# A change to a kernel

A Trainium2 kernel in Tile. Each change is traced through the code before it is run; then its result is given, and at the end why.

## The inputs

From the reference program:

~~~python
D_MODEL = 1024
BATCH = 1
SEQ = 128
DEPTH = 1
DEC_BATCH = 1
DEC_SEQ = 2048
PAST_LEN = 128
GRID_W = 64
D_MIX = D_MODEL
D_A = D_MIX // 2
D_B = D_MIX - D_A
H_A = 4
DK = D_A // H_A
DV = D_A // H_A
G_B = 4
C_B = D_B // G_B
CHUNK_MLP = 128
ROWS_PER_CHUNK = CHUNK_MLP // GRID_W
DN_CHUNK = 64
CONV_W = 3
D_FF = 4 * D_MODEL
N_MOD = 6
PROJ = 4 * D_A + 4 * H_A + 2 * D_B
EPS = 1e-6
kernel_name = 'hybrid_deltanet_gmlp_dit_step'
_drawn_inputs = setup_inputs
def setup_inputs(seed: int = 0) -> dict:
    key = jax.random.key(seed)
    ks = jax.random.split(key, 24)
    f32 = jnp.float32
    nrm = lambda k, shape, s: jax.random.normal(k, shape, f32) * s
    x_prompt = nrm(ks[0], (BATCH, SEQ, D_MODEL), 1.0)
    x_sample = nrm(ks[1], (DEC_BATCH, DEC_SEQ, D_MODEL), 1.0)
    state_delta = nrm(ks[2], (DEC_BATCH, DEPTH, 2, H_A, DK, DV), 0.2)
    c = nrm(ks[3], (DEC_BATCH, D_MODEL), 1.0)
    c_ctx = nrm(ks[4], (D_MODEL,), 1.0)
    w_mod = nrm(ks[5], (DEPTH, D_MODEL, N_MOD * D_MODEL), 0.5 * D_MODEL ** -0.5)
    b_mod = nrm(ks[6], (DEPTH, N_MOD * D_MODEL), 0.02)
    norm_mix = 1.0 + nrm(ks[7], (DEPTH, D_MODEL), 0.02)
    w_in = nrm(ks[8], (DEPTH, D_MODEL, PROJ), D_MODEL ** -0.5)
    conv_qkv = nrm(ks[9], (DEPTH, CONV_W, 3 * D_A), CONV_W ** -0.5)
    a_log = jnp.log(jax.random.uniform(ks[10], (DEPTH, 2, H_A), f32, 1.0, 16.0))
    dt = jnp.exp(jax.random.uniform(ks[11], (DEPTH, 2, H_A), f32, math.log(1e-3), math.log(1e-1)))
    dt_bias = dt + jnp.log(-jnp.expm1(-dt))
    o_norm = 1.0 + nrm(ks[12], (DEPTH, DV), 0.02)
    w_spatial = nrm(ks[13], (DEPTH, G_B, CHUNK_MLP, CHUNK_MLP), CHUNK_MLP ** -0.5)
    b_spatial = 1.0 + nrm(ks[14], (DEPTH, G_B, CHUNK_MLP), 0.02)
    w_out = nrm(ks[15], (DEPTH, D_MIX, D_MODEL), D_MIX ** -0.5)
    norm_ffn = 1.0 + nrm(ks[16], (DEPTH, D_MODEL), 0.02)
    w_ff1 = nrm(ks[17], (DEPTH, D_MODEL, D_FF), D_MODEL ** -0.5)
    w_ff2 = nrm(ks[18], (DEPTH, D_FF, D_MODEL), D_FF ** -0.5)
    norm_final = 1.0 + nrm(ks[19], (D_MODEL,), 0.02)
    return {'x_prompt': x_prompt, 'x_sample': x_sample, 'state_delta': state_delta,
            'c': c, 'c_ctx': c_ctx, 'w_mod': w_mod, 'b_mod': b_mod, 'norm_mix': norm_mix,
            'w_in': w_in, 'conv_qkv': conv_qkv, 'a_log': a_log, 'dt_bias': dt_bias,
            'o_norm': o_norm, 'w_spatial': w_spatial, 'b_spatial': b_spatial, 'w_out': w_out,
            'norm_ffn': norm_ffn, 'w_ff1': w_ff1, 'w_ff2': w_ff2, 'norm_final': norm_final}
def setup_inputs(seed=0):
    import zlib
    import numpy as np
    out = dict(_drawn_inputs(seed))
    spreads = {}
    factors = {'state_delta': 5.958,
     'o_norm': 8.0,
     'b_spatial': 8.0,
     'norm_ffn': 6.52,
     'norm_final': 2.847}
    for name, (base, spread) in spreads.items():
        noise = np.random.default_rng([zlib.crc32(name.encode()), seed]).standard_normal(out[name].shape)
        drawn = base * np.exp(spread * noise) if base else spread * noise
        out[name] = __import__('jax').numpy.asarray(drawn.astype(out[name].dtype))
    for name, factor in factors.items():
        out[name] = (out[name] * factor).astype(out[name].dtype)
    return out
~~~

## The kernel

This version passes the check below. Parts that the changes do not touch are left out, as marked.

~~~python
from contextlib import ExitStack
import concourse.bass as bass
import concourse.tile as tile
from concourse import mybir
from concourse.masks import make_identity
from concourse._compat import with_exitstack
F32 = mybir.dt.float32
F32R = mybir.dt.float32r
F16 = mybir.dt.float16
U16 = mybir.dt.uint16
BF16 = mybir.dt.bfloat16
AF = mybir.ActivationFunctionType
# ... lines 13 to 15 left out
P = 128
D = 1024
KT = D // P
# ... lines 19 to 25 left out
BLOCKS = [(0, 1, 2), (3, 4, 5), (6, 7, 8), (9, 10, 11), (12, 13, 14), (15, 16)]
def interleave(*lists):
    order = []
    for li, steps in enumerate(lists):
        n = len(steps)
        for i, s in enumerate(steps):
            order.append(((i + 0.5) / n, li, i, s))
    for _, _, _, s in sorted(order, key=lambda e: e[:3]):
# ... lines 34 to 39 left out
LATE = 0.1
EARLY = 0.13
PARTS = ((0, 2), (2, 4), (4, 6), (6, 8))
HT = 4
NV = 7
LEAD = 5
ORDER = (1, 5, 2, 6, 7, 3, 4)
# ... lines 47 to 53 stand in the diff
@with_exitstack
def hybrid_step(
    ctx: ExitStack,
    tc: tile.TileContext,
    x_prompt, x_sample, x_columns, state_delta, c_columns, v_columns, w_mod, b_mod, w_in, w_ab,
    a_log, dt_bias, w_spatialT, w_out, w_ff1, w_ff2, norm_final,
    y_prompt, y_sample, new_state,
):
    nc = tc.nc
    V, A, G, T = nc.vector, nc.scalar, nc.gpsimd, nc.tensor
    load = nc.sync.dma_start
    store = nc.sync.dma_start
# ... lines 66 to 71 left out
    def f32(ap):
        return ap.bitcast(F32)
    cp = ctx.enter_context(tc.tile_pool(name="const", bufs=1))
    edge = ctx.enter_context(tc.tile_pool(name="edge", bufs=1, side="right"))
    dp = ctx.enter_context(tc.tile_pool(name="dram", bufs=1, space=DRAM))
    mod_d = dp.tile([2, 6 * D], F32, name="mod_d")
# ... lines 78 to 90 left out
    x2_d = dp.tile([NTOK, D], F32, name="x2_d")
    h2_d = {t: dp.tile([P, KT, P], F32, name=f"h2_{t}_d") for t in range(2, NT, 2)}
    hop_d = {(g, o): dp.tile([P, 4, 2, 512], F32, name=f"hop_{g}_{o}_d") for g in range(2) for o in range(1, 8)}
    z_d = [dp.tile([4 if a else 1, P, 2, NK, P], F32, name=f"z{a}_d") for a in range(5)]
    s1_d, s2_d = ([dp.tile([4, P, NK, P], F32, name=f"s{i}{g}_d") for g in range(2)] for i in (1, 2))
    t_d = {(i, k): dp.tile([P, 512], F32, name=f"t{i}_{k}_d") for i in (5, 6, 7, 4) for k in range(NK)}
    ident = cp.tile([P, P], F32, name="ident")
    make_identity(nc, ident)
# ... lines 99 to 105 stand in the diff
    sg2 = cp.tile([P, P], F16, name="sg2")
    om = {w: cp.tile([P, P], F16, name=f"om{w}") for w in (2, 4, 8, 16, 32)}
    def make_masks(bd):
        one16 = wp.tile([P, P], F16, tag="w", name="one16")
        V.memset(one16, 1.0)
        for w in (2, 4, 8, 16, 32, 64):
            m = sg2 if w == 2 else wp.tile([P, P], F16, tag="w", name=f"bd{w}")
            m3 = m.rearrange("p (a b) -> p a b", b=w)
            o3 = one16.rearrange("p (a b) -> p a b", b=w)
            G.affine_select(out=m3, in_=o3, pattern=[[-w, P // w], [0, w]], compare_op=ALU.is_ge,
                            fill=0.0, base=0, channel_multiplier=1)
            G.affine_select(out=m3, in_=m3, pattern=[[w, P // w], [0, w]], compare_op=ALU.is_ge,
                            fill=0.0, base=w - 1, channel_multiplier=-1)
            bd[w] = m
    def join_masks(bd):
        for w in (2, 4, 8, 16, 32):
            V.tensor_tensor(out=om[w], in0=bd[2 * w], in1=bd[w], op=ALU.subtract)
        for _ in range(2):
            V.tensor_tensor(out=sg2, in0=sg2, in1=ident16, op=ALU.subtract)
    def bc4(ap):
        return ap.unsqueeze(1).to_broadcast([P, 4, P])
    rq = cp.tile([P, NT, H], F32, name="rq")
    ssq = cp.tile([P, NT, H], F32, name="ssq")
    nbeta = cp.tile([P, NT, 8], F32, name="nbeta")
    hbeta = cp.tile([P, NT, 8], F32, name="hbeta")
    gcol = cp.tile([P, NT, 8], F32, name="gcol")
    neg2 = cp.tile([P, NT, 8], F32, name="neg2")
    eglg = cp.tile([P, NT, 8], F32, name="eglg")
    egl = cp.tile([P, NT, 8], F32, name="egl")
    vec = cp.tile([P, 73], F32, name="vec")
    a1 = cp.tile([P, 2, KT], F32, name="a1")
    b1 = cp.tile([P, 2, KT], F32, name="b1")
    a2 = cp.tile([P, 2, KT], F32, name="a2")
    b2 = cp.tile([P, 2, KT], F32, name="b2")
    alog = cp.tile([P, 8], F32, name="alog")
    dtb = cp.tile([P, 8], F32, name="dtb")
    scond = cp.tile([P, KT, 2], F32, name="scond")
    smp = ctx.enter_context(tc.tile_pool(name="small", bufs=4, reuse_waits="tile"))
    wp = ctx.enter_context(tc.tile_pool(name="wp", bufs=49, reuse_waits="tile"))
    wst = ctx.enter_context(ExitStack())
    pmp = wst.enter_context(tc.tile_pool(name="pmp", bufs=1, space=PSUM, reuse_waits="tile"))
    def pm1():
        return pmp.tile([P, 512], F32, tag="pm", name="pm", bufs=2)
    def rsqrt_cols(out, ss, n, scale, eps):
        t = smp.tile([P, 72], F32, tag="rsq", name="rsq", bufs=2)
        np_ = ss.shape[0]
        V.tensor_scalar(out=t[:np_, :n], in0=ss, scalar1=scale, scalar2=eps, op0=ALU.mult, op1=ALU.add)
        G.tensor_tensor(out=out, in0=t[:np_, :n], in1=nhalf[:np_, :n], op=ALU.pow)
    sp = wst.enter_context(tc.tile_pool(name="stage", bufs=NS, reuse_waits="tile"))
    def raw_w(src, pool=None, tag="w"):
        t = (pool or wp).tile([P, 512], F32, tag=tag, name="raw")
        load(out=t, in_=src)
        return t
    def split_w(raw, pool=None, tag="w", low=V):
        h = (pool or wp).tile([P, 512], F32R, tag=tag, name="wH")
        lo = (pool or wp).tile([P, 512], F32R, tag=tag, name="wL")
        A.copy(h, raw)
        low.tensor_tensor(out=lo, in0=raw, in1=f32(h), op=ALU.subtract)
        return h, lo
    def load_split(src):
        return split_w(raw_w(src, sp, "raw"))
# ... lines 167 to 174 left out
    def wrow(row):
        t = w512("row")
        load(out=t, in_=row.to_broadcast([P, 512]))
        return t
    def mm3(ps, trip, first=True, last=True, more=False):
        n = len(trip)
        for i, (lh, ll, rh, rl) in enumerate(trip):
# ... lines 182 to 191 stand in the diff
            raw = stage() if stage else sp.tile([P, 512], F32, tag="raw", name="raw")
            load(out=raw, in_=w_mod[0, k * P : (k + 1) * P, jc * 512 : (jc + 1) * 512])
            return raw
        def f(k):
            if pair:
                if k == 0:
                    u[0], u[1] = fetch_raw(0), fetch_raw(1)
                raw = u.pop(k)
# ... lines 200 to 203 left out
            if k == 0:
                if pair:
                    u["acc"] = pair()
                else:
                    u["acc"] = [pool.tile([P, 512], F32, tag=f"acc{c}", name="acc", bufs=1) for c in range(2)]
            for c, acc in enumerate(u["acc"]):
                if k == 0:
                    V.tensor_scalar_mul(acc, raw, scond[:, k, c : c + 1])
                else:
                    V.scalar_tensor_tensor(out=acc, in0=raw, scalar=scond[:, k, c : c + 1], in1=acc,
                                           op0=ALU.mult, op1=ALU.add)
# ... lines 215 to 233 stand in the diff
        p1 = ph.enter_context(tc.tile_pool(name="p1", bufs=2, reuse_waits="tile"))
        pf = ph.enter_context(tc.tile_pool(name="p1f", bufs=2, reuse_waits="tile"))
        ppj = ph.enter_context(tc.tile_pool(name="p1pj", bufs=3, space=PSUM, reuse_waits="tile"))
        ppt = ph.enter_context(tc.tile_pool(name="p1pt", bufs=3, space=PSUM, reuse_waits="tile"))
        def pj(dt=F32):
            return ppj.tile([P, 512], dt, tag="pj", name="pj", bufs=3)
        def pt():
            return ppt.tile([P, 512], F32, tag="pt", name="pt", bufs=3)
        ones = p1.tile([P, P], F32, tag="ones", name="ones", bufs=1)
        V.memset(ones, 1.0)
        mcum = []
        for d in range(2):
            m = p1.tile([P, P], F32, tag=f"mcum{d}", name=f"mcum{d}", bufs=1)
            s = 1 if d == 0 else -1
            G.affine_select(out=m, in_=ones, pattern=[[s, P]], compare_op=ALU.is_ge, fill=0.0, base=0,
                            channel_multiplier=-s)
            mcum.append(m)
        ab = p1.tile([P, NT + 1, 16], F32, tag="ab", name="ab", bufs=1)[:, 0:NT, :]
        cvec = smp.tile([P, 16], F32, tag="c16", name="cvec")
        load(out=cvec, in_=c_columns)
        st_ = smp.tile([P, 16], F32, tag="c16", name="c16")
        A.activation(st_, cvec, AF.Tanh, scale=0.5)
        V.scalar_tensor_tensor(out=st_, in0=st_, scalar=1.0, in1=cvec, op0=ALU.add, op1=ALU.mult)
        V.tensor_scalar_mul(scond.rearrange("p k c -> p c k"), st_.rearrange("p (c k) -> p c k", c=2), 0.5)
        sc32 = p1.tile([P, KT, 32], F32, tag="sc32", name="sc32", bufs=1)
        V.memset(sc32, 0.0)
        V.tensor_copy(sc32[:, :, 0:2], scond)
        sel = p1.tile([P, 64], F32, tag="sel", name="sel", bufs=1)
        bias1 = sel[:, 32:40]
        V.tensor_copy(sel[:, 0:32], ident[:, 0:32])
        for j in range(1, 4):
            V.tensor_tensor(out=sel[:, 0:32], in0=sel[:, 0:32], in1=ident[:, 32 * j : 32 * j + 32], op=ALU.add)
        row_end = []
        def in_row(fn):
            start = len(tc.nc.cur_bb.bb.instructions)
            fn()
            made = [x for x in tc.nc.cur_bb.bb.instructions[start:] if x.engine == mybir.EngineType.PE]
            for x in made:
                if row_end:
                    tc.add_manual_dep(x, row_end[-1].name, mybir.DependencyInfo(
                        mybir.DependencyClass.NoSync, mybir.DependencyReason.DATA), reason="order")
            row_end.append(made[-1])
        def behind_row(fn):
            start = len(tc.nc.cur_bb.bb.instructions)
            got = fn()
            for x in tc.nc.cur_bb.bb.instructions[start:]:
                if x.engine in COMPUTE:
                    tc.add_manual_dep(x, row_end[-1].name, mybir.DependencyInfo(
                        mybir.DependencyClass.NoSync, mybir.DependencyReason.DATA), reason="order")
            return got
        def norm_rows(dst):
            np_ = dst.shape[0]
            junk = p1.tile([P, D], BF16, tag="junk", name="junk", bufs=1)
            ss = smp.tile([P, 1], F32, tag="ss", name="ss")
            r = smp.tile([P, 1], F32, tag="r", name="r")
            A.activation(junk[:np_, :], dst, AF.Square, accum_out=ss[:np_, :])
            rsqrt_cols(r[:np_, :], ss[:np_, :], 1, 1.0 / D, EPS)
            V.tensor_scalar_mul(dst, dst, r[:np_, :])
        abW = p1.tile([P, KT, P], F32R, tag="abW", name="abW", bufs=1)
        V.tensor_copy(abW, zcol.unsqueeze(2).to_broadcast([P, KT, P]))
        V.tensor_copy(abW[:, :, 32:34], scond)
        V.tensor_tensor(out=abW[:, :, 64:66], in0=scond, in1=f32(abW)[:, :, 32:34], op=ALU.subtract)
        def mod_load(half, c0):
            return [raw_w(w_mod[0, k * P : (k + 1) * P, c0 + half * 512 : c0 + half * 512 + 512])
                    for k in range(KT)]
        def mod_products(raws):
            pm = pm1()
            def part(k0, k1):
                for k in range(k0, k1):
                    j = 32 * (k % 4)
                    T.matmul(pm[j : j + 32, :], sc32[:, k, :], raws[k], start=k < 4, stop=k >= 4)
            return pm, part
        def mod_columns(pm, half, dst, bias, weight=None):
            row = p1.tile([P, 512], F32, tag="mrow", name="mrow", bufs=1)
            A.copy(row, pm)
            pc = pm1()
            def columns():
                for i in range(4):
                    T.matmul(pc[:, 2 * i : 2 * i + 2], row[:, i * P : (i + 1) * P], sel[:, 0:2], start=True, stop=True)
            in_row(columns)
            ks = slice(half * 4, half * 4 + 4)
            d = dst[:, :, ks]
            V.tensor_tensor(out=d, in0=pc[:, 0:8].rearrange("p (k c) -> p c k", c=2),
                            in1=bias[:, ks].unsqueeze(1).to_broadcast([P, 2, 4]), op=ALU.add)
            if weight is not None:
                V.tensor_tensor(out=d, in0=d, in1=weight[:, ks].unsqueeze(1).to_broadcast([P, 2, 4]), op=ALU.mult)
        def split_mod_steps(jc):
            u = {}
            def f(k):
                if k == 0:
                    u["ps"] = pm1()
                raw = raw_w(w_mod[0, k * P : (k + 1) * P, jc * 512 : (jc + 1) * 512], sp, "raw")
                h, lo = split_w(raw, pool=sp, tag="raw")
                T.matmul(u["ps"], abW[:, k, :], h, start=k == 0, stop=False)
                T.matmul(u["ps"], abW[:, k, :], lo, start=False, stop=k == KT - 1)
                if k == KT - 1:
                    row = p1.tile([2, 512], F32, tag="mrow", name="mrow", bufs=1)
                    load(out=row, in_=b_mod[0:1, jc * 512 : (jc + 1) * 512].to_broadcast([2, 512]))
                    V.tensor_tensor(out=row, in0=u["ps"][32:34, :], in1=row, op=ALU.add)
                    V.tensor_tensor(out=row, in0=u["ps"][64:66, :], in1=row, op=ALU.add)
                    store(out=mod_d[:, jc * 512 : (jc + 1) * 512], in_=row)
            return [lambda k=k: f(k) for k in range(KT)]
        xh = p1.tile([P, D], F32, tag="xh", name="xh", bufs=1)[0:10, :]
# ... lines 337 to 370 stand in the diff
            return raw_w(w_in[0, k * P : (k + 1) * P, gi * 512 : (gi + 1) * 512])
        W1 = {0: [], 1: [], 2: []}
        def halo_rows():
            for tab, op in ((a1, ALU.mult), (b1, ALU.add)):
                V.tensor_tensor(out=hal, in0=hal, in1=tab[:, 1, :].unsqueeze(2).to_broadcast([P, KT, 10]), op=op)
            V.tensor_copy(halH, hal)
            V.tensor_tensor(out=halL, in0=hal, in1=f32(halH), op=ALU.subtract)
        def prep_block(bi):
            tiles = BLOCKS[bi]
            n = len(tiles) * P
            if bi == 0:
# ... lines 382 to 386 left out
            xs = []
            def load_x(t):
                if bi == 0:
                    xs.append(xs0[t])
                    return
                x = p1.tile([P, D], F32, tag="x", name="x", bufs=3)
                load(out=x, in_=xrow(t))
                if t == tiles[0]:
                    xs.append(smp.tile([P, 3], F32, tag="ss3", name="xss"))
                i = t - tiles[0]
                junk = p1.tile([P, D], BF16, tag="junk", name="junk", bufs=1)
                A.activation(junk, x, AF.Square, accum_out=xs[0][:, i : i + 1])
            def columns_r():
                nt = len(tiles)
                r = smp.tile([P, 3], F32, tag="rk", name="xr")
                rsqrt_cols(r[:, :nt], xs[0][:, :nt], nt, 1.0 / D, EPS)
                diag = p1.tile([P, 3, P], F32, tag="diag", name="diag", bufs=1)
                V.tensor_tensor(out=diag[:, :nt, :], in0=ident.unsqueeze(1).to_broadcast([P, nt, P]),
                                in1=r[:, :nt].unsqueeze(2).to_broadcast([P, nt, P]), op=ALU.mult)
                xs.append(diag)
            def rows_r():
                pr = pt()
                T.matmul(pr[:, :n], ones, xs[1][:, : len(tiles), :].rearrange("p a b -> p (a b)"), start=True,
                         stop=True)
                xs[1] = p1.tile([P, 384], F32, tag="rrow", name="rrow", bufs=1)
                A.copy(xs[1][:, :n], pr[:, :n])
            pairs = []
            def load_pair(j):
                x = p1.tile([P, D], F32, tag="x", name="xT", bufs=3)
                x = x[:, : 2 * n].rearrange("p (k t) -> p k t", k=2)
                load(out=x, in_=x_columns.rearrange("(k p) t -> p k t", p=P)[:, 2 * j : 2 * j + 2, c0 - P : c0 - P + n])
                pairs.append(x)
            zc, hc = [], []
            if bi == 0:
                zc, hc = [(0, 1), (129, 131)], []
            elif bi == 5:
# ... lines 423 to 428 stand in the diff
                kL = p1.tile([P, 416], F32R, tag="h", name="kL", bufs=24)
                for c, e in zc:
                    G.tensor_copy(kH[:, c:e], zcol[:, 0 : e - c])
                    G.tensor_copy(kL[:, c:e], zcol[:, 0 : e - c])
                for col, j in hc:
# ... lines 434 to 443 stand in the diff
                                     scale=a1[:, cd, k : k + 1], bias=b1[:, cd, k : k + 1])
                    for s, o, m, _ in wide:
                        V.tensor_copy(kH[:, s : s + m], full[:, o : o + m])
                        V.tensor_tensor(out=kL[:, s : s + m], in0=full[:, o : o + m], in1=f32(kH)[:, s : s + m],
                                        op=ALU.subtract)
                else:
                    if k == 2:
                        load_pair(3)
                    b = b1[:, 1, k : k + 1]
                    V.scalar_tensor_tensor(out=full[:, :n], in0=pairs[k // 2][:, k % 2, :], scalar=a1[:, 1, k : k + 1],
                                           in1=xs[1][:, :n], op0=ALU.mult, op1=ALU.mult)
                    A.activation(kH[:, 1 : n + 1], full[:, :n], AF.Identity, bias=b)
                    V.scalar_tensor_tensor(out=kL[:, 1 : n + 1], in0=full[:, :n], scalar=b,
                                           in1=f32(kH)[:, 1 : n + 1], op0=ALU.add, op1=ALU.subtract)
                for s, o, m, _ in segs:
                    store(out=hH_d[:, k, c0 + o : c0 + o + m], in_=f32(kH)[:, s : s + m])
                    store(out=hL_d[:, k, c0 + o : c0 + o + m], in_=f32(kL)[:, s : s + m])
                hH.append(kH)
                hL.append(kL)
            blk = (hH, hL, ncol, segs)
# ... lines 464 to 469 stand in the diff
            tiles = BLOCKS[bi]
            nt = len(tiles)
            n = nt * P
            c0 = tiles[0] * P
            j = gi * 4 + h
            u = {}
            def project(k):
                if k == 0:
                    u["ps"] = (pt if bi == 0 and j == 6 else pj)()
                wh, wl = W1[gi][k]
                mm3(u["ps"][:, :ncol], [(wh[:, h * P : (h + 1) * P], wl[:, h * P : (h + 1) * P],
                                         hH[k][:, :ncol], hL[k][:, :ncol])], first=k == 0, last=k == KT - 1)
                if k == KT - 1:
                    convolve()
            def convolve():
# ... lines 485 to 487 left out
                for s, o, m, _ in segs:
                    A.activation(cv[:, o : o + m], ps[:, s : s + m], AF.Copy, scale=convw[:, 1, j : j + 1])
                for s, o, m, _ in segs:
                    for w, sh in ((0, -1), (2, 1)):
                        V.scalar_tensor_tensor(out=cv[:, o : o + m], in0=ps[:, s + sh : s + sh + m],
                                               scalar=convw[:, w, j : j + 1], in1=cv[:, o : o + m],
                                               op0=ALU.mult, op1=ALU.add)
                A.activation(x2[:, :n], cv[:, :n], AF.Tanh, scale=0.5)
                V.scalar_tensor_tensor(out=x2[:, :n], in0=x2[:, :n], scalar=1.0, in1=cv[:, :n], op0=ALU.add,
                                       op1=ALU.mult)
                if gi == 0:
                    store(out=qT_d[:, h, c0 : c0 + n], in_=x2[:, :n])
            def to_tokens():
                pq = pt()
                for i in range(nt):
                    T.transpose(pq[:, i * P : (i + 1) * P], u["x2"][:, i * P : (i + 1) * P], ident)
                rows = slice(c0, c0 + n)
                if gi == 2:
                    tk = pf.tile([P, 3, P], F32, tag="tk", name="tk", bufs=4)
                    A.copy(tk[:, :nt, :], pq[:, :n].rearrange("p (a b) -> p a b", b=P))
                    store(out=vt_d[rows, h * P : (h + 1) * P].rearrange("(a p) d -> p a d", p=P),
                          in_=tk[:, :nt, :])
                    return
                junk = p1.tile([P, P], F32, tag="junk2", name="junk2", bufs=1)
                if gi == 0:
                    for i, t in enumerate(tiles):
# ... lines 514 to 516 left out
                ss = smp.tile([P, 3], F32, tag="ss3", name="ss3")
                rk = smp.tile([P, 3], F32, tag="rk", name="rk")
# ... lines 519 to 524 left out
                store(out=kt_d[rows, h * P : (h + 1) * P].rearrange("(a p) d -> p a d", p=P),
                      in_=kn[:, :nt, :])
            def to_features():
                u["kTt"] = kTt = pf.tile([P, 384], F32, tag="kTt", name="kTt", bufs=3)
                pk = pt()
                for i in range(nt):
                    T.transpose(pk[:, i * P : (i + 1) * P], u["kn"][:, i, :], ident)
                V.tensor_copy(kTt[:, :n], pk[:, :n])
                store(out=kT_d[:, h, c0 : c0 + n], in_=kTt[:, :n])
            def products(q):
                kTt = u["kTt"]
                for dst, rhs in ((kk_d, kTt), (qk_d, q["x2"])):
                    ps = pt()
# ... lines 538 to 542 left out
                    store(out=dst[tiles[0] : tiles[0] + nt, :, h, :].rearrange("a p d -> p a d"),
# ... lines 544 to 548 left out
        def ab_block(blk, bi):
# ... lines 550 to 564 left out
            def to_tokens():
# ... lines 566 to 569 left out
                dst = ab[:, BLOCKS[bi][0] : BLOCKS[bi][0] + nt, :]
# ... lines 571 to 573 left out
        def decay_steps():
# ... lines 575 to 592 left out
            def f1():
                _, xa, ea, u, p_, s2, gg = (s8(i) for i in range(7))
                V.tensor_tensor(out=u, in0=u, in1=ea, op=ALU.mult)
                V.tensor_tensor(out=s2, in0=u, in1=u, op=ALU.mult)
                V.tensor_scalar(out=p_, in0=s2, scalar1=2.0 / 17, scalar2=2.0 / 15, op0=ALU.mult, op1=ALU.add)
                for co in (13, 11, 9, 7, 5, 3, 1):
                    V.tensor_tensor(out=p_, in0=p_, in1=s2, op=ALU.mult)
                    V.tensor_scalar_add(p_, p_, 2.0 / co)
                V.tensor_tensor(out=p_, in0=p_, in1=u, op=ALU.mult)
                V.scalar_tensor_tensor(out=p_, in0=xa, scalar=0.0, in1=p_, op0=ALU.max, op1=ALU.add)
            def f2():
# ... lines 604 to 606 left out
                V.tensor_tensor(out=gg, in0=p_, in1=nea.unsqueeze(1).to_broadcast([P, NT, 8]), op=ALU.mult)
                gd = gg.rearrange("p t (d h) -> p d t h", d=2)
                pg = pt()
                for d in range(2):
                    gcd = c["x"][1][:, d * 68 : d * 68 + 68]
                    V.tensor_copy(gcd.rearrange("p (t h) -> p t h", h=H), gd[:, d])
                    T.matmul(pg[:, d * 68 : d * 68 + 68], mcum[d], gcd, start=True, stop=True)
                V.tensor_copy(gcol.rearrange("p t (d h) -> p d t h", d=2),
                              pg[:, 0:136].rearrange("p (d t h) -> p d t h", d=2, h=H))
            def f3():
                pl = pt()
                T.matmul(pl[:, 0:136], ones, s8(6).rearrange("p t c -> p (t c)"), start=True, stop=True)
                pl3 = pl[:, 0:136].rearrange("p (t c) -> p t c", c=8)
                A.activation(egl, pl3, AF.Exp)
                V.scalar_tensor_tensor(out=eglg, in0=gcol, scalar=-1.0, in1=pl3, op0=ALU.mult, op1=ALU.add)
                A.activation(eglg, eglg, AF.Exp)
                A.activation(neg2, gcol, AF.Exp)
                V.scalar_tensor_tensor(out=neg2, in0=neg2, scalar=-2.0, in1=hbeta, op0=ALU.mult, op1=ALU.mult)
            def f4():
                gflat = gcol.rearrange("p t c -> p (t c)")
                pr = pt()
                T.transpose(pr[:, 0:P], gflat[:, 0:P], ident)
                T.transpose(pr[0:8, P : 2 * P], gflat[:, P:136], ident)
# ... lines 630 to 635 left out
                for dst, src in ((g_d, grow), (eg_d, erow)):
                    store(out=dst[0:P, :], in_=src[:, 0:P])
                    store(out=dst[P:136, :], in_=src[0:8, P:])
# ... lines 639 to 642 left out
        def first_rows(t):
            head["th", t] = w512("th")
            for nm, src in (("hH", hH_d), ("hL", hL_d)):
                head[nm, t] = []
                for k in range(0, KT, 4):
                    ht = wp.tile([P, 4, P], F32R, tag="w", name=nm)
                    load(out=f32(ht), in_=src[:, k : k + 4, t * P : (t + 1) * P])
                    head[nm, t] += [ht[:, i, :] for i in range(4)]
        def second_mods():
            load(out=wsT, in_=w_spatialT)
            mrow = wp.tile([32, P], F32, tag="w", name="mrow4")
            load(out=mrow, in_=mod_d[:, 3 * D : 5 * D].rearrange("c (a b) -> c a b", b=P))
            pc = pt()
            T.transpose(pc[:, 0:32], mrow, ident[:32, :32])
            pc4 = pc[:, 0:32].rearrange("p (c a k) -> p c a k", c=2, a=2)
            V.tensor_copy(b2, pc4[:, :, 0, :])
            for cd in range(2):
                V.scalar_tensor_tensor(out=a2[:, cd, :], in0=pc4[:, cd, 1, :], scalar=1.0, in1=vec[:, 24:32],
                                       op0=ALU.add, op1=ALU.mult)
        mods = [st for jc in range(4, 10) for st in (split_mod_steps(jc) if jc == 4 else mod_steps(jc, p1))]
# ... lines 663 to 702 stand in the diff
        wv = [lambda k=k: W1[2].append(load_split(w_in[0, k * P : (k + 1) * P, 1024:1536])) for k in range(KT)]
        decay = decay_steps()
        prev = None
        side = []
        for bi in range(len(BLOCKS)):
            nxt = prep_block(bi + 1) if bi + 1 < len(BLOCKS) else None
            if bi == 0:
                order = [(1, 0), (1, 1), (1, 2), (1, 3), (0, 0), (0, 1), (0, 2), (0, 3)]
            else:
                order = [(gi, h) for gi in (1, 0) for h in range(4)]
            order = order + [(2, h) for h in range(4)]
            at = {e: n for n, e in enumerate(order)}
            tile_of = {}
# ... lines 716 to 722 stand in the diff
                    side += wv[2 * n - 4 : 2 * n - 2]
                nm = MOD_STEPS[n] if bi == 0 else n != 6
                side += mods[:nm]
                del mods[:nm]
                if n == 5 and nxt is None:
                    side.append(second_mods)
                if n in (10, 11) and nxt is None:
# ... lines 730 to 733 left out
                if n == 1:
                    if bi:
                        ab1, ab2 = ab_block(blk, bi)
# ... lines 737 to 758 left out
                interleave(main, side)
                side = []
            if nxt is not None:
                blk = nxt[0]
# ... lines 763 to 765 left out
    bs = vec[:, 69:73]
    def h2_steps(t, psum, tmp, wide=w512, part=None, half=None, src=None, own=None):
        u = {}
        cd = cond(t)
        wide, part, half = wide, part or wide, half or w512
        def rows():
            u["x"] = [wide("x"), wide("x")]
            for n in range(2):
                load(out=u["x"][n], in_=x2_d[t * P : (t + 1) * P, n * 512 : (n + 1) * 512])
        def squares():
            if src:
                u["x"] = src()
            u["ss"] = smp.tile([P, 2], F32, tag="ss2", name="ss2")
            for n in range(2):
                A.activation(tmp(), u["x"][n], AF.Square, accum_out=u["ss"][:, n : n + 1])
            if t % 2:
                u["y"] = [part("y"), part("y")]
                for h, y in enumerate(u["y"]):
                    load(out=y.rearrange("p (k d) -> p k d", k=4), in_=h2_d[t + 1][:, h * 4 : h * 4 + 4, :])
        def norm2():
            u["r"] = smp.tile([P, 1], F32, tag="r", name="r")
            V.tensor_tensor(out=u["ss"][:, 0:1], in0=u["ss"][:, 0:1], in1=u["ss"][:, 1:2], op=ALU.add)
            rsqrt_cols(u["r"], u["ss"][:, 0:1], 1, 1.0 / D, EPS)
# ... lines 789 to 791 left out
        def trans2(half):
# ... lines 793 to 808 left out
        def put(o, src):
            c = (t - 1) % 8 // 2 * P
            dst = hop_d[t <= 8, o][:, :, :, c : c + P]
# ... lines 812 to 838 left out
        return sp.tile([P, 512], F32, tag="raw", name="sraw")
# ... lines 840 to 843 left out
        side, bufs = ("A", 2) if n else ("B", 5)
# ... lines 845 to 850 left out
    with ExitStack() as ph:
# ... lines 852 to 854 left out
        hp = ph.enter_context(tc.tile_pool(name="hp", bufs=8, reuse_waits="tile"))
        fp = ph.enter_context(tc.tile_pool(name="fp", bufs=1, reuse_waits="tile"))
        psj = ph.enter_context(tc.tile_pool(name="psj", bufs=2, space=PSUM, reuse_waits="tile"))
# ... lines 858 to 861 left out
        def pj():
            nj.append(1)
            return pm1() if len(nj) % 4 in (1, 2) else psj.tile([P, 512], F32, tag="j", name="pj", bufs=2)
# ... lines 865 to 868 left out
        def q32(tag, bufs=1, pool=None):
            return (pool or dl).tile([P, 4, P], F32, tag=tag, name=tag, bufs=bufs)
        def load_rows(src, t, d, tag, bufs, pool=None):
# ... lines 872 to 892 left out
        def unit(t, d, last=False):
# ... lines 894 to 918 left out
            def _():
# ... lines 920 to 924 left out
            def _():
# ... lines 926 to 934 left out
            def _():
# ... lines 936 to 943 left out
            def _():
# ... lines 945 to 955 left out
            def _():
# ... lines 957 to 966 left out
            def _():
                s = u["s"]
                def turned():
# ... lines 970 to 984 left out
            def _():
# ... lines 986 to 1001 left out
                    V.tensor_tensor(out=o, in0=p, in1=u["of"].rearrange("p (h d) -> p h d", h=H), op=ALU.add)
# ... lines 1003 to 1009 left out
        def pair(us):
# ... lines 1011 to 1028 left out
            def turn(c):
                @steps.append
                def _():
# ... lines 1032 to 1037 left out
            def half(ap, i, w):
# ... lines 1039 to 1044 left out
            def level(w):
                @steps.append
                def _():
# ... lines 1048 to 1057 left out
                def _():
                    py, px = packed(pd8(), w), packed(pd8(), w)
                    def first():
                        for lo, hi, d in spans:
                            pm = half(pms[w], 1 - d, w)
# ... lines 1063 to 1078 left out
            def _():
# ... lines 1080 to 1087 left out
            def _():
# ... lines 1089 to 1100 left out
            def _():
# ... lines 1102 to 1109 left out
            def _():
# ... lines 1111 to 1115 left out
                    V.tensor_tensor(out=u["T"], in0=p, in1=mine("Y", c), op=ALU.add)
# ... lines 1117 to 1187 left out
            return fp.tile([P, 512], F32, tag="part", name=name, bufs=4)
        def fhalf(name, dt):
            return sp.tile([P, 512], dt, tag="raw", name=name)
# ... lines 1191 to 1213 left out
        def o_steps(du):
# ... lines 1215 to 1239 left out
            def trans(half):
                def f():
# ... lines 1242 to 1252 left out
                    hs = hp.tile([P, 4, P], F32R, tag="h", name="oH")
# ... lines 1254 to 1272 left out
                        V.tensor_tensor(out=tmp, in0=u["ps"], in1=ga, op=ALU.mult)
# ... lines 1274 to 1286 left out
        def at(time, fn, kind=None):
# ... lines 1288 to 1304 left out
        for i, u in enumerate(units):
# ... lines 1306 to 1324 left out
            if i > NT:
                at(i, lambda u=u: o_loads(u))
                first, second = o_steps(u)
# ... lines 1328 to 1338 left out
        for n, (t, gi) in enumerate([(t, "g") for t in range(HT)] + [(t, gi) for gi in "gvu" for t in (4, 5)]
# ... lines 1340 to 1343 left out
            main, later = f2[t][1][gi]
# ... lines 1345 to 1351 left out
        for key, _, st in flat:
# ... lines 1353 to 1356 left out
        for _ in range(3):
# ... lines 1358 to 1362 left out
        for size, st in flat:
            part = (done + size / 2) / total
# ... lines 1365 to 1369 left out
        first, second = o_steps(units[1])
        for part, st, kind in first:
# ... lines 1372 to 1395 left out
        for time, _, f, kind in sorted(events, key=lambda e: e[:2]):
# ... lines 1397 to 1399 left out
        V.scalar_tensor_tensor(out=out, in0=src, scalar=0.0, in1=src, op0=ALU.max, op1=ALU.mult)
# ... lines 1401 to 1404 left out
    def add(out, a, b, op=ALU.add):
        V.tensor_tensor(out=out, in0=a, in1=b, op=op)
# ... lines 1407 to 1414 left out
    NP = DFF // 512
    x0 = {}
    class Unit:
# ... lines 1418 to 1420 left out
        def load(self, i, kh):
            for q in range(2):
                self.raw[i, kh, q] = r = w512("raw")
                r0, c0 = kh * 512 + q * 256, self.jp * 512 + i * 256
                load(out=r.rearrange("p (a c) -> p a c", a=2),
                     in_=w_ff1[0, r0 : r0 + 256, c0 : c0 + 256].rearrange("(a p) c -> p a c", p=P))
# ... lines 1427 to 1511 left out
        def single(self, o, q):
# ... lines 1513 to 1518 left out
            xh, xl = x0[kh]
            mm3(self.ps0[:, i * 256 : i * 256 + 256],
                [(xh[:, 2 * q + j, :], xl[:, 2 * q + j, :], h[:, j, :], lo[:, j, :]) for j in range(2)],
                first=o == 1 and q == 0, last=o == 4 and q == 1)
# ... lines 1523 to 1542 left out
    acc = {}
# ... lines 1544 to 1561 left out
        load(out=t, in_=src)
# ... lines 1563 to 1589 left out
    def s_parts(i, u, q):
        ks = slice(4 * q, 4 * q + 4)
# ... lines 1592 to 1671 left out
    def mrow():
# ... lines 1673 to 1676 left out
    m0 = {n: [e[0] for e in todo].index(n) for n in range(len(products))}
    tiles = {n: [] for n in range(8)}
# ... lines 1679 to 1711 left out
    half = [p for p, e in enumerate(seq) if e[1] == NP][0]
# ... lines 1713 to 1724 left out
    turns = {}
# ... lines 1726 to 1762 left out
    for m, (n, i, u, q) in enumerate(todo):
        us = products[n][1]
# ... lines 1765 to 1808 left out
def _layout(x):
# ... lines 1810 to 1812 left out
    return dict(
# ... lines 1814 to 1816 left out
        v_columns=columns(x["b_mod"][0, : 2 * D], x["norm_mix"], x["norm_ffn"], x["conv_qkv"], x["o_norm"],
# ... lines 1818 to 1821 left out
def kernel(**inputs):
# ... lines 1823 to 1830 left out
    for name in _INS:
        a = _np.ascontiguousarray(inputs[name])
        arrays[f"in_{name}_dram"] = a
        args.append(nc.dram_tensor(f"in_{name}_dram", a.shape, _mybir.dt.from_np(a.dtype), kind="ExternalInput").ap())
    for i, (shape, dtype) in enumerate(_OUTS):
        dt = _mybir.dt.from_np(_np.dtype(dtype))
        args.append(nc.dram_tensor(f"out_{i}_dram", shape, dt, kind="ExternalOutput").ap())
# ... lines 1838 to 1841 left out
~~~

## The check

Each version is built for the chip and then run in the instruction-level simulator with its race detector on. The run must end, and the outputs must be finite and agree with the reference within bounds. A version can fail by a data race, a semaphore race, a deadlock, NaN or inf, wrong values, a read of memory that it has not written, or a refusal by the build. The simulator fills memory that was never written with NaN and refuses most reads of bytes that still belong to an earlier tile. Tile gives a tile its slot at its first write; tiles of one tag take their slots in the order in which the code first writes them, while other ready work may be reordered; a deadlock over slots is found when the kernel is built.

## Change 1, to the kernel above

~~~diff
--- before.py
+++ after.py
@@ -47,7 +47,7 @@
 ORDER1 = (1, 5, 2, 6, 0, 7, 3, 4)
 NK = DFF // P // 2
 AHEAD = 3
-WARM = 12
+WARM = 8
 COMPUTE = (mybir.EngineType.DVE, mybir.EngineType.Activation, mybir.EngineType.Pool)
 WINDOWS = [2.0, 0.0, -0.13, 0.87, -2.1, 18.9, 17.58, 18.3,
            2.0, 0.0, -0.13, 0.87, 1.0, 1.38, 1.6875, 2.6875, 3.17, 3.71]
@@ -99,7 +99,7 @@
     wsT = cp.tile([P, 4, P], F32, name="wsT")
     ident16 = cp.tile([P, P], F16, name="ident16")
     V.tensor_copy(ident16, ident)
-    nhalf = cp.tile([P, 88], F32, name="nhalf")
+    nhalf = cp.tile([P, 96], F32, name="nhalf")
     V.memset(nhalf, -0.5)
     zcol = edge.tile([P, 3 * KT], F32, name="zcol")[:, 0:KT]
     V.memset(zcol, 0.0)
@@ -182,10 +182,6 @@
             T.matmul(ps, lh, rh, start=first and i == 0, stop=False, skip_group_check=more)
             T.matmul(ps, lh, rl, start=False, stop=False, skip_group_check=more)
             T.matmul(ps, ll, rh, start=False, stop=last and i == n - 1, skip_group_check=more)
-    pick = smp.tile([P, 2, 2], F32, tag="pick", name="pick", bufs=1)
-    V.memset(pick, 0.0)
-    V.memset(pick[:, 0, 0:1], 1.0)
-    V.memset(pick[:, 1, 1:2], 1.0)
     def mod_steps(jc, pool, stage=None, psum=None, pair=None):
         u = {}
         def fetch_raw(k):
@@ -215,19 +211,24 @@
             if k == KT - 1 and not pair:
                 total()
             elif k == KT - 1:
-                u["row"] = pair()[0][0:2, :]
+                u["row"] = pair()[0][0:33, :]
                 bias(u["row"])
+        def one(c):
+            return slice(32 * c, 32 * c + 1)
         def bias(row):
-            load(out=row, in_=b_mod[0:1, jc * 512 : (jc + 1) * 512].to_broadcast([2, 512]))
+            for c in range(2):
+                load(out=row[one(c), :], in_=b_mod[0:1, jc * 512 : (jc + 1) * 512])
         def total():
             ps = (psum or pm1)()
             for c, acc in enumerate(u["acc"]):
-                T.matmul(ps[0:2, :], pick[:, c, :], acc, start=c == 0, stop=c == 1)
-            row = u["row"] if pair else pool.tile([2, 512], F32, tag="mrow", name="mrow", bufs=1)
+                T.matmul(ps[32 * c : 32 * c + 32, :], nhalf[:, 0:32], acc, start=True, stop=True)
+            row = u["row"] if pair else pool.tile([33, 512], F32, tag="mrow", name="mrow", bufs=1)
             if not pair:
                 bias(row)
-            V.tensor_tensor(out=row, in0=ps[0:2, :], in1=row, op=ALU.add)
-            store(out=mod_d[:, jc * 512 : (jc + 1) * 512], in_=row)
+            for c in range(2):
+                V.scalar_tensor_tensor(out=row[one(c), :], in0=ps[one(c), :], scalar=-2.0, in1=row[one(c), :],
+                                       op0=ALU.mult, op1=ALU.add)
+                store(out=mod_d[c : c + 1, jc * 512 : (jc + 1) * 512], in_=row[one(c), :])
         return [lambda k=k: f(k) for k in range(KT)] + ([total] if pair else [])
     head = {}
     with ExitStack() as ph:
@@ -337,34 +338,24 @@
         for m in range(5):
             r0 = 255 + 384 * m
             nc.scalar.dma_start(out=xh[2 * m : 2 * m + 2, :], in_=x_sample[0, r0 : r0 + 2, :])
-        m0 = mod_load(0, 0)
-        load(out=vec, in_=v_columns)
-        convw = vec[:, 32:68].rearrange("p (w a) -> p w a", w=3)
-        V.tensor_scalar_add(bias1, vec[:, 8:16], 1.0)
-        m1 = mod_load(0, D)
-        norm_rows(xh)
-        hal = p1.tile([P, 12 * KT], F32, tag="hal", name="hal", bufs=1)[:, : 10 * KT].rearrange("p (k j) -> p k j", k=KT)
-        halH = p1.tile([P, 12 * KT], F32R, tag="halH", name="halH", bufs=1)[:, : 10 * KT].rearrange("p (k j) -> p k j", k=KT)
-        halL = p1.tile([P, 12 * KT], F32R, tag="halL", name="halL", bufs=1)[:, : 10 * KT].rearrange("p (k j) -> p k j", k=KT)
-        pm, part = mod_products(m0)
-        in_row(lambda: part(0, KT))
-        mod_columns(pm, 0, b1, vec[:, 0:8])
-        ps = pt()
-        in_row(lambda: [T.transpose(ps[:, k * 10 : k * 10 + 10], xh[:, k * P : (k + 1) * P], ident[:10, :10])
-                        for k in range(KT)])
-        V.tensor_copy(hal, ps[:, 0:80].rearrange("p (k j) -> p k j", k=KT))
         xs0 = []
         for t in BLOCKS[0]:
             x = p1.tile([P, D], F32, tag="x", name="x", bufs=3)
             load(out=x, in_=xrow(t))
             xs0.append(x)
-        pm, part = mod_products(m1)
-        in_row(lambda: part(0, KT))
-        mod_columns(pm, 0, a1, bias1, vec[:, 16:24])
-        ps = pt()
-        in_row(lambda: [T.matmul(ps[:, 0:P], ones, mcum[0], start=True, stop=True) for _ in range(WARM)])
+        m0 = mod_load(0, 0)
+        load(out=vec, in_=v_columns)
+        convw = vec[:, 32:68].rearrange("p (w a) -> p w a", w=3)
+        m1 = mod_load(0, D)
+        norm_rows(xh)
         for x in xs0:
             norm_rows(x)
+        V.tensor_scalar_add(bias1, vec[:, 8:16], 1.0)
+        hal = p1.tile([P, 12 * KT], F32, tag="hal", name="hal", bufs=1)[:, : 10 * KT].rearrange("p (k j) -> p k j", k=KT)
+        halH = p1.tile([P, 12 * KT], F32R, tag="halH", name="halH", bufs=1)[:, : 10 * KT].rearrange("p (k j) -> p k j", k=KT)
+        halL = p1.tile([P, 12 * KT], F32R, tag="halL", name="halL", bufs=1)[:, : 10 * KT].rearrange("p (k j) -> p k j", k=KT)
+        def warm(dst, n):
+            in_row(lambda: [T.matmul(dst[:, 0:P], ones, mcum[0], start=True, stop=True) for _ in range(n)])
         def load_w1(gi, ks):
             return [w1_raw(gi, k) for k in ks]
         def w1_raw(gi, k):
@@ -423,6 +414,12 @@
                 zc, hc = [(n + 1, n + 2)], [(0, 8)]
             else:
                 hc = [(0, 2 * bi - 2), (n + 1, 2 * bi + 1)]
+            turned = {}
+            def turn_rows(k):
+                turned[k] = ps = pt()
+                for i, x in enumerate(xs):
+                    T.transpose(ps[:, i * P : (i + 1) * P], x[:, k * P : (k + 1) * P], ident)
+                T.matmul(ps[:, 3 * P : 3 * P + 1], xh[:, k * P : (k + 1) * P], ident[:10, 1:2], start=True, stop=True)
             def column(k):
                 full = p1.tile([P, 416], F32, tag="full", name="full", bufs=2)
                 kH = p1.tile([P, 416], F32R, tag="h", name="kH", bufs=24)
@@ -434,10 +431,7 @@
                     G.tensor_copy(kH[:, col : col + 1], f32(halH)[:, k, j : j + 1])
                     G.tensor_copy(kL[:, col : col + 1], f32(halL)[:, k, j : j + 1])
                 if bi == 0:
-                    ps = pt()
-                    for i, x in enumerate(xs):
-                        T.transpose(ps[:, i * P : (i + 1) * P], x[:, k * P : (k + 1) * P], ident)
-                    T.matmul(ps[:, 3 * P : 3 * P + 1], xh[:, k * P : (k + 1) * P], ident[:10, 1:2], start=True, stop=True)
+                    ps = turned.pop(k)
                     wide = [segs[0], (131, P, 2 * P + 1, 1)]
                     for s, o, m, cd in wide:
                         A.activation(full[:, o : o + m], ps[:, o : o + m], AF.Identity,
@@ -464,6 +458,8 @@
             first = [lambda t=t: load_x(t) for t in tiles]
             if bi:
                 first += [lambda: (columns_r(), load_pair(0)), lambda: (rows_r(), load_pair(1)), lambda: load_pair(2)]
+            if bi == 0:
+                return blk, first, [(lambda k=k: turn_rows(k), lambda k=k: column(k)) for k in range(KT)]
             return blk, first, [lambda k=k: column(k) for k in range(KT)]
         def feature_tile(blk, bi, gi, h):
             hH, hL, ncol, segs = blk
@@ -663,40 +659,79 @@
         blk, xs_, cols = prep_block(0)
         for st in xs_:
             st()
+        turns, cols = zip(*cols)
         wr = load_w1(1, range(4))
         abr = p1.tile([P, KT, 16], F32, tag="abr", name="abr", bufs=1)
         load(out=abr, in_=w_ab)
         m2 = mod_load(1, 0)
         m3 = mod_load(1, D)
-        W1[1] += [split_w(r) for r in wr[:2]]
         wk = load_w1(1, range(4, KT))
         wq = load_w1(0, range(KT))
         us = [feature_tile(blk, 0, 1, h) for h in range(4)]
         ab1, ab2 = ab_block(blk, 0)
         bands = {}
-        for k in range(4):
-            in_row(cols[k])
-            in_row(lambda: [u["main"][k]() for u in us])
-            if k < 2:
-                W1[1].append(behind_row(lambda: split_w(wr[2 + k])))
-            if k == 0:
-                V.tensor_copy(abW[:, :, 0:16], abr)
-                V.tensor_tensor(out=abW[:, :, 16:32], in0=abr, in1=f32(abW)[:, :, 0:16], op=ALU.subtract)
-                make_masks(bands)
-            if k % 2 == 0:
-                pm, part = mod_products((m2, m3)[k // 2])
-            in_row(lambda: part(k % 2 * 4, k % 2 * 4 + 4))
-            if k == 1:
-                mod_columns(pm, 1, b1, vec[:, 0:8])
+        def heads(ks, hs=range(4)):
+            in_row(lambda: [us[h]["main"][k]() for h in hs for k in ks])
+        pm, part = mod_products(m0)
+        wps = pt()
+        for k0 in range(0, KT, 4):
+            warm(wps, WARM)
+            in_row(lambda: part(k0, k0 + 4))
+        in_row(turns[0])
+        in_row(turns[1])
+        mod_columns(pm, 0, b1, vec[:, 0:8])
+        pm, part = mod_products(m1)
+        for k0 in range(0, KT, 4):
+            warm(wps, WARM)
+            in_row(lambda: part(k0, k0 + 4))
+        warm(wps, 4)
+        mod_columns(pm, 0, a1, bias1, vec[:, 16:24])
+        W1[1] += [split_w(r) for r in wr[:2]]
+        warm(wps, WARM + 4)
+        cols[0]()
+        heads([0])
+        V.tensor_copy(abW[:, :, 0:16], abr)
+        V.tensor_tensor(out=abW[:, :, 16:32], in0=abr, in1=f32(abW)[:, :, 0:16], op=ALU.subtract)
+        make_masks(bands)
+        in_row(turns[2])
+        cols[1]()
+        pm, part = mod_products(m2)
+        W1[1].append(behind_row(lambda: split_w(wr[2])))
+        in_row(lambda: part(0, 4))
+        heads([1])
+        W1[1].append(behind_row(lambda: split_w(wr[3])))
+        in_row(turns[3])
+        cols[2]()
+        in_row(lambda: part(4, 8))
+        heads([2])
+        mod_columns(pm, 1, b1, vec[:, 0:8])
+        in_row(turns[4])
+        cols[3]()
+        pm, part = mod_products(m3)
+        in_row(lambda: part(0, 4))
+        heads([3])
+        in_row(turns[5])
         W1[1] += [behind_row(lambda: split_w(r)) for r in wk]
+        in_row(lambda: part(4, 8))
         in_row(lambda: ab1(0, 4))
         mod_columns(pm, 1, a1, bias1, vec[:, 16:24])
-        for k in (4, 5):
-            in_row(cols[k])
-            in_row(lambda: [u["main"][k]() for u in us])
+        warm(pm, WARM)
+        cols[4]()
+        heads([4])
+        in_row(turns[6])
+        cols[5]()
+        in_row(turns[7])
         cols[6]()
+        heads([5], (0, 1))
         cols[7]()
+        heads([6], (0, 1))
+        heads([7], (0, 1))
         W1[0] += [behind_row(lambda: split_w(r, low=G)) for r in wq[:4]]
+        heads([5, 6, 7], (2,))
+        ps = pt()
+        in_row(lambda: [T.transpose(ps[:, k * 10 : k * 10 + 10], xh[:, k * P : (k + 1) * P], ident[:10, :10])
+                        for k in range(KT)])
+        V.tensor_copy(hal, ps[:, 0:80].rearrange("p (k j) -> p k j", k=KT))
         behind_row(lambda: join_masks(bands))
         halo_rows()
         wq = [lambda r=r: W1[0].append(behind_row(lambda: split_w(r, low=G))) for r in wq[4:]]
@@ -716,7 +751,9 @@
             for n, (gi, h) in enumerate(order):
                 u = us[n] if bi == 0 and n < 4 else feature_tile(blk, bi, gi, h)
                 tile_of[gi, h] = u
-                main = u["main"][6:] if bi == 0 and n < 4 else u["main"]
+                main = u["main"]
+                if bi == 0 and n < 4:
+                    main = main[5:] if n == 3 else []
                 if bi == 0 and n < 2:
                     side += wq[2 * n : 2 * n + 2]
                 if bi == 0 and 2 <= n <= 5:
~~~

### Trace

1. Diff in order, facts only.
 - `WARM` goes 12 to 8; `nhalf` grows from 88 to 96 columns.
 - `pick` goes. `total` multiplies `nhalf[:, 0:32]` into partitions 0-31 and 32-63 of one bank. The bias row becomes 33 partitions high, with rows 0 and 32 used (tag `mrow`, or the `pair` tile).
 - The block 0 `x` loads and norms move earlier. The `hal` transposes move behind the head products.
 - Block 0 transposes leave `column` for `turn_rows(k)`, which holds a `pt` tile until `column(k)`.
 - The prologue is rewritten: `heads`, `warm(wps, ...)`, `warm(pm, WARM)`. Tags `pt` (3 banks), `pm` (2), `pj` (3), `w` (49 slots).
 - The main loop gives `main = []` for n = 0..2 of block 0 and `main[5:]` for n = 3.

2. `total`. Is the sum scaled correctly? `nhalf` is memset to -0.5, so every output row is -0.5 times the partition sum, and `scalar=-2.0` restores it. Both matmuls have `start=True` in one bank. The Trainium skill's PSUM page limits the clear to the written 32-partition quadrants, so the second start leaves the first result alone. Rows 0 and 32 are both written by `load` before `scalar_tensor_tensor` reads them. Its three tensor operands start on the same partition, and only `in0` is in PSUM. The stores take exactly rows 0 and 32. Closed.

3. `nhalf` readers: `rsqrt_cols` uses at most 72 columns and `total` uses 32, all memset. The growth is 32 bytes per partition, while `pick` gives up its 16 bytes of payload. No concern.

4. Moved loads and norms. `x` has 3 buffers and block 0 has 3 tiles. `norm_rows` runs on `xh` and three `x`, so four `ss` and four `r` against `bufs=4`. `bias1` is written after the load of `vec` and before the first `mod_columns` that takes it. `halH` is read only for blocks above 0, since block 0 has `hc = []`; `halo_rows()` still follows the copy into `hal`. Closed.

5. Tag `w`. First writes: m0 8, m1 8, wr 4, m2 8, m3 8, wk 4, wq 8 = 48 of 49. The first splits need 4 more: one takes the free slot and the others come from m0, whose last reader `part(4, 8)` stands earlier in the row. After m0 and m1 go, 32 are live. Two splits make 36 less 2 = 34, and the masks add 6 to reach 40. The splits of wr[2] and wr[3] leave about 41, then m2 frees 8 before wk adds 8. No cycle here.

6. Tag `pt`, first trips. `project` takes `pt` when `j == 6`, which is head 2 of gi 1. The first writes are `wps`, turned 0, turned 1, then head 2 in `heads([0])`. The last warm on `wps` stands before `heads([0])`, so head 2 gets a bank. Turned 2 waits for turned 0, which `cols[0]` reads earlier. Middle trips: turned 3 enters after `cols[1]`, turned 4 after `cols[2]`, turned 5 after `cols[3]`. After turned 5 the three banks are head 2, turned 4 and turned 5: full, until `cols[4]`.

7. Tag `pj` at the same point: heads 0, 1 and 3 have each taken a bank at k = 0 and accumulate to k = 7. All three are full; none is released until its `convolve`.

8. Tag `pm`, 2 banks. m0, its `pc`, m1, its `pc`, m2, its `pc` come and go: each `mod_columns` copies `pm` to `row` before `pc` is written, and nothing touches m0, m1 or m2 afterwards. Then `pm, part = mod_products(m3)` takes a bank, and after `in_row(lambda: part(4, 8))` stand:
 `in_row(lambda: ab1(0, 4))`, `mod_columns(pm, 1, a1, ...)`, `warm(pm, WARM)`.
 `mod_columns` does not rebind `pm`, so `warm` writes `pm[:, 0:P]` of the m3 tile. Its release depends on all accessors, so the m3 bank is held past `columns`.

9. Which bank does `ab1` take? Its body is left out. The printed PSUM pools add up to 2 + 3 + 3 = 8 banks, all there are, so a new accumulator must come from one of them.
 - From `pm`: m3 and ab fill both banks. `pc` in `mod_columns` needs a third. It waits for m3's release, which waits for `warm(pm)`. `warm` is in the row behind `columns`, which writes `pc`. That is a cycle.
 - From `pt`: by step 6 the tag is full, and turned 4 is released only by `cols[4]`. `cols[4]` reads `a1[:, cd, 4]`, written by `mod_columns(pm, 1, a1, ...)`, whose `columns` are in the row behind `ab1`. That is a cycle.
 - From `pj`: by step 7 it is full. The heads' last products need columns 4..7, and these need the same `a1`. That is a cycle too.

10. Could something break these? The edges of `in_row` bind every PE instruction behind the last of the previous row, so `warm` cannot overtake `columns`, nor `columns` overtake `ab1`. In the old code `turn_rows` did not hold banks ahead, and no `warm(pm)` stood after the copy, so `pt` had room or m3 was released at `A.copy(row, pm)`. The only escape is an `ab1` that evacuates a `pm` bank within its first half or writes inside another live tile. The unseen lines would have to show that.

11. Remaining places. Heads 0 and 1 run k = 5, 6, 7 in order and head 2 afterwards; head 3 has `main[5:]`, so each k runs once. Three `convolve` calls now precede any `to_tokens`, so three `x2` tiles are live; their buffer count is in unseen lines and is not relied on. The `hal` transposes take a `pt` bank after turned 7 has been read, so nothing further arises.

12. Weighing. Arithmetic, shapes and the `w` slots close. The bank count at `ab1(0, 4)` closes a cycle for each of the three PSUM tags in the ordinary reading of `ab1` as an accumulator kept over both halves. It holds on every schedule and is found when the kernel is built, before any value is computed. The forecast is a deadlock over PSUM slots, with the hidden body of `ab1` as the remaining doubt.

Verdict before the run: it deadlocks (chance of passing: 22 in 100).

### Result

The version deadlocked.

~~~text
DeadlockException: Deadlock detected!
Tile x_935 (needed by I-936, InstDMACopy from kernel.py::384) is waiting for a slot of tag 'x' (without tag= or offset=, a tile's tag is its name) of pool 'p1' (bufs=3); all of that tag's slots are held by x_262, x_264, x_266.
Tile raw_1088 (needed by I-1089, InstDMACopy from kernel.py::157) is waiting for a slot of tag 'raw' (without tag= or offset=, a tile's tag is its name) of pool 'stage' (bufs=4); all of that tag's slots are held by raw_1020, raw_1029, raw_980, raw_986.
Tile mrow_1625 (needed by I-1626, InstDMACopy from kernel.py::332) is waiting for a slot of tag 'mrow' (without tag= or offset=, a tile's tag is its name) of pool 'p1' (bufs=1); all of that tag's slots are held by mrow_726.
Tile pm_728 (needed by I-729, InstMatmult from kernel.py::313) is waiting for a slot of tag 'pm' (without tag= or offset=, a tile's tag is its name) of pool 'pmp' (bufs=2); all of that tag's slots are held by pm_675, pm_717.
If the tiles on a line above must be live at the same time, raise bufs= for their tag or give some of them another tag.
  line 1875, in kernel: with _tile.TileContext(nc, **_TC) as tc:
~~~

## Trying a fix

Step 9's `pm` branch: `pm_728` is `pc` beside `mrow_726`; by count `pm_675` is m3 and `pm_717` likely `ab1`. The later `warm(pm, WARM)` keeps `pm_675` unreleased. The warming products need a separate `pm` tile, taken after `pc`, which holds nothing early.

~~~diff
--- before.py
+++ after.py
@@ -716,5 +716,5 @@
         in_row(lambda: ab1(0, 4))
         mod_columns(pm, 1, a1, bias1, vec[:, 16:24])
-        warm(pm, WARM)
+        warm(pm1(), WARM)
         cols[4]()
         heads([4])
~~~

The m3 tile now ends at `A.copy(row, pm)`, so `pc` takes its bank beside `ab1`. The addition that reads `pc` frees it for the warm tile, which is first written after `columns` and has no later accessor. `cols[4]` then gets its `a1`, so the `pt` queue drains too. The remaining risk is a count the first deadlock hid, such as the `x2` buffers for three early `convolve` calls. Chance of passing: 80 in 100.

The patched version passed the check.

The pass confirms that with the warm products off the m3 tile the slots can be ordered; the patched version was not run on a chip. The patch cures the fault for the check and keeps the change. It gives up an overlap: these products now wait for the addition that reads `pc`. That the second bank belongs to `ab1` was a guess at left-out lines. The calls `warm(wps, ...)` need no mending.

## Why change 1 failed

The deciding rule comes from the code and the message: a slot is released after its tile's last accessor, and a wait for a slot together with the order edges of `in_row` can form a cycle. Before change 1 the warm products wrote a `pt` tile, so none of them wrote a `pm` tile again after its copy.

On a chip. The build stops while the instructions are being ordered, so no program exists and nothing reaches a chip.

The trace in hindsight. The forecast was right. Steps 8 and 9 decided it and hold. Step 9 rested on the left-out body of `ab1`; the id count makes tag `pm` the likely reading, and the pass of the patched version, which changes only the warm tile, agrees with it. The `pt` and `pj` branches were conditional and are not what the message reports. Step 11 left the `x2` buffer count open; the patched version passed with it.

To carry over. When filler matmuls chained by order edges are added, find which tile the variable names at that line, and check that no earlier link of the chain needs the bank that this last access keeps.
